# A change to a kernel

A Trainium2 kernel in Tile. Each change is traced through the code before it is run; then its result is given, and at the end why.

## The inputs

From the reference program:

~~~python
D_MODEL = 2048
BATCH = 1
SEQ = 256
DEPTH = 1
GRID_W = 64
CTX_LEN = 256
EPS = 1e-6
POOL_GROUPS = 4
POOL_WINDOWS = (2, 4, 8, 16)
POOL_W = D_MODEL // 2
POOL_GC = POOL_W // POOL_GROUPS
POOL_OUT = D_MODEL // POOL_GROUPS
FOUR_GROUPS = 4
FOUR_W = D_MODEL // 2
FOUR_GC = FOUR_W // FOUR_GROUPS
D_SSD = D_MODEL
HEAD_DIM = 64
SSD_HEADS = D_SSD // HEAD_DIM
SSD_GROUPS = 4
HEADS_PER_GROUP = SSD_HEADS // SSD_GROUPS
D_STATE = 128
CONV_W = 5
CHUNK = 128
D_FF = ((8 * D_MODEL // 3 + 255) // 256) * 256
XBC = D_SSD + 2 * SSD_GROUPS * D_STATE
SSD_IN = XBC + 2 * SSD_HEADS
Z_OFF = SSD_IN
POOL_OFF = Z_OFF + D_SSD
FOUR_OFF = POOL_OFF + POOL_W
GATE_OFF = FOUR_OFF + FOUR_W
N_IN = GATE_OFF + 3 * D_MODEL
kernel_name = "hybrid_pool_fourier_ssd_prefix_dit"
_drawn_inputs = setup_inputs
def setup_inputs(seed: int = 0) -> dict:
    key = jax.random.key(seed)
    ks = jax.random.split(key, 26)
    f32 = jnp.float32
    nrm = lambda k, shape, s: jax.random.normal(k, shape, f32) * s
    dt0 = jnp.exp(jax.random.uniform(ks[12], (DEPTH, 2, SSD_HEADS), f32, math.log(1e-3), math.log(1e-1)))
    return {
        "x": nrm(ks[0], (BATCH, SEQ, D_MODEL), 1.0),
        "c": nrm(ks[1], (BATCH, D_MODEL), 1.0),
        "ctx": nrm(ks[2], (BATCH, CTX_LEN, D_MODEL), 1.0),
        "c_ctx": nrm(ks[3], (D_MODEL,), 1.0),
        "w_ada": nrm(ks[4], (DEPTH, D_MODEL, 6 * D_MODEL), 0.5 * D_MODEL ** -0.5),
        "b_ada": nrm(ks[5], (DEPTH, 6 * D_MODEL), 0.01),
        "norm_mix_w": 1.0 + nrm(ks[6], (DEPTH, D_MODEL), 0.05),
        "norm_ffn_w": 1.0 + nrm(ks[7], (DEPTH, D_MODEL), 0.05),
        "w_in": nrm(ks[8], (DEPTH, D_MODEL, N_IN), D_MODEL ** -0.5),
        "conv_w": nrm(ks[9], (DEPTH, CONV_W, XBC), CONV_W ** -0.5),
        "conv_b": nrm(ks[10], (DEPTH, XBC), 0.01),
        "a_log": jnp.log(jax.random.uniform(ks[11], (DEPTH, 2, SSD_HEADS), f32, 1.0, 16.0)),
        "dt_bias": dt0 + jnp.log(-jnp.expm1(-dt0)),
        "d_skip": 1.0 + nrm(ks[13], (DEPTH, SSD_HEADS), 0.1),
        "ssd_norm_w": 1.0 + nrm(ks[14], (DEPTH, D_SSD), 0.05),
        "w_ssd_out": nrm(ks[15], (DEPTH, D_SSD, D_MODEL), D_SSD ** -0.5),
        "w_pool": nrm(ks[16], (DEPTH, POOL_GROUPS, POOL_GC, POOL_OUT), POOL_GC ** -0.5),
        "pool_scale": 1.0 + nrm(ks[17], (DEPTH, D_MODEL), 0.05),
        "w_fourier": nrm(ks[18], (DEPTH, FOUR_W, D_MODEL), FOUR_W ** -0.5),
        "w_out": nrm(ks[19], (DEPTH, D_MODEL, D_MODEL), D_MODEL ** -0.5),
        "w_ffn_gate": nrm(ks[20], (DEPTH, D_MODEL, D_FF), D_MODEL ** -0.5),
        "w_ffn_up": nrm(ks[21], (DEPTH, D_MODEL, D_FF), D_MODEL ** -0.5),
        "w_ffn_down": nrm(ks[22], (DEPTH, D_FF, D_MODEL), D_FF ** -0.5),
        "final_norm_w": 1.0 + nrm(ks[23], (D_MODEL,), 0.05),
    }
def setup_inputs(seed=0):
    import zlib
    import numpy as np
    out = dict(_drawn_inputs(seed))
    spreads = {}
    factors = {'ctx': 5.477,
     'c_ctx': 5.234,
     'b_ada': 4.558,
     'norm_mix_w': 3.438,
     'norm_ffn_w': 3.723,
     'conv_b': 59.61,
     'd_skip': 200.0,
     'ssd_norm_w': 23.834,
     'pool_scale': 6.794}
    for name, (base, spread) in spreads.items():
        noise = np.random.default_rng([zlib.crc32(name.encode()), seed]).standard_normal(out[name].shape)
        drawn = base * np.exp(spread * noise) if base else spread * noise
        out[name] = __import__('jax').numpy.asarray(drawn.astype(out[name].dtype))
    for name, factor in factors.items():
        out[name] = (out[name] * factor).astype(out[name].dtype)
    return out
~~~

## The kernel

This version passes the check below.

~~~python
from contextlib import ExitStack
import numpy as np
import concourse.bacc as bacc
import concourse.bass as bass
import concourse.tile as tile
from concourse import mybir
from concourse._compat import with_exitstack
from concourse.bass_utils import run_bass_kernel_spmd
F32 = mybir.dt.float32
F32R = mybir.dt.float32r
AF = mybir.ActivationFunctionType
ALU = mybir.AluOpType
P = 128
D = 2048
KT = D // P
SEQ = 256
CTX = 256
EPS = 1e-6
GRID_W = 64
POOL_WINDOWS = (2, 4, 8, 16)
HEADS = 32
HD = 64
XBC = 3072
B_OFF = 2048
C_OFF = 2560
DT_OFF = 3072
Z_OFF = 3136
POOL_OFF = 5184
FOUR_OFF = 6208
GATE_OFF = 7232
N_IN = 13376
D_FF = 5632
CH = 512
NFC = D_FF // CH
PP_C = 0
PP_NM = 32
PP_NF = 48
PP_BSHM = 64
PP_BSCM = 80
PP_BSHF = 96
PP_BSCF = 112
PP_CW = 128
PP_CB = 248
PP_DSK = 272
PP_SN = 288
PP_DTB = 304
PP_AL = 305
PP_N = 306
CC_LE = 0
CC_GT = 128
CC_GE = 256
CC_LT = 384
CC_ONE = 512
CC_ID = 640
CC_SEL = 768
CC_N = 770
WORK_AT = (0, 1, 8)
FETCH, STAGE, AT_W = 8, 1, 4
QR, QE = 4, 1
APART, APART2, TURNS0, TURNS1 = 3, 3, 1, 1
ORDER = "u P x0 c x1 u s0 x2 s1 z0 F x3 P z1 s2 p0 F z2 p1 f0 s3 z3 p2 f1 Y f2 p3 q0 f3 q1 q2 q3"
BG = {"x": 0.5, "z": 0.5, "u": 0.5, "p": 0.35, "F": 0.35, "f": 0.35, "q": 0.35, "s": 0.45}
@with_exitstack
def hybrid_block(ctx: ExitStack, tc, io):
    nc = tc.nc
    x, cx = io["x"], io["ctx"]
    w_ada, w_in = io["w_ada"], io["w_in"]
    V, S, T = nc.vector, nc.scalar, nc.tensor
    def pool(name, bufs, **kw):
        return ctx.enter_context(tc.tile_pool(name=name, bufs=bufs, **kw))
    cst = pool("cst", 1)
    wp = pool("wp", 4)
    hp = pool("hp", 30)
    qp = pool("qp", 8)
    psp = pool("psp", 4, space=bass.MemoryType.PSUM)
    in_order = tc.manual_schedule(engines={mybir.EngineType.SP})
    in_order.__enter__()
    names = [0]
    last = [None]
    def load(dst, src):
        with tc.issue_after(last[0].ins):
            nc.sync.dma_start(dst, src)
    def nm(s):
        names[0] += 1
        return f"{s}{names[0]}"
    def H(shape, dt=F32, nme="h"):
        return hp.tile(shape, dt, tag="H", name=nm(nme))
    def Q(shape, dt=F32, nme="q"):
        return qp.tile(shape, dt, tag="Q", name=nm(nme))
    def TB(shape, nme="t"):
        return H(shape, nme=nme)
    def acc(shape=(P, CH)):
        return psp.tile(list(shape), F32, tag="acc", name=nm("acc"))
    def aux(shape=(P, CH)):
        return psp.tile(list(shape), F32, tag="aux", name=nm("aux"))
    def C(shape, dt=F32, nme="c"):
        n = nm(nme)
        return cst.tile(shape, dt, tag=n, name=n)
    def split(hi, lo, src):
        S.copy(hi, src)
        V.tensor_tensor(lo, src, hi.bitcast(F32), ALU.subtract)
    def stage_raw(src, n=CH):
        raw = wp.tile([P, 2, n], F32, tag="raw", name=nm("raw"), bufs=4)
        last[0] = nc.sync.dma_start(raw, src)
        return raw
    def stage(src, n=CH, raw=None):
        raw = raw or stage_raw(src, n)
        hi = wp.tile([P, 2, n], F32R, tag="hi", name=nm("whi"), bufs=3)
        lo = wp.tile([P, 2, n], F32R, tag="lo", name=nm("wlo"), bufs=3)
        split(hi, lo, raw)
        return hi, lo
    def rows(w, k0, nk, c0, n):
        return w[k0 * P : (k0 + nk) * P, c0 : c0 + n].rearrange("(k p) n -> p k n", p=P)
    def mm3(out, ah, al, bh, bl, first, last):
        T.matmul(out, ah, bh, start=first, stop=False)
        T.matmul(out, ah, bl, start=False, stop=False)
        T.matmul(out, al, bh, start=False, stop=last)
    pp = C([P, PP_N], nme="pp")
    cc = C([P, CC_N], nme="cc")
    nc.sync.dma_start(pp, io["pp"])
    LE, GT = cc[:, CC_LE : CC_LE + P], cc[:, CC_GT : CC_GT + P]
    GE, LT = cc[:, CC_GE : CC_GE + P], cc[:, CC_LT : CC_LT + P]
    ONE, ID = cc[:, CC_ONE : CC_ONE + P], cc[:, CC_ID : CC_ID + P]
    SEL = cc[:, CC_SEL : CC_SEL + 2]
    eps = C([P, 1], nme="eps")
    V.memset(eps, EPS)
    eps4 = C([P, 1], nme="eps4")
    V.memset(eps4, 4 * EPS)
    tok = []
    for t in range(4):
        src = (x if t < 2 else cx)[(t % 2) * P : (t % 2 + 1) * P, :]
        halves = [H([P, 1024], nme="xt") for _ in range(2)]
        for i, h in enumerate(halves):
            nc.sync.dma_start(h, src[:, i * 1024 : (i + 1) * 1024])
        tok.append(halves)
        if t == 0:
            nc.sync.dma_start(cc, io["cc"])
    sil = C([P, 32], nme="sil")
    th = C([P, 32], nme="th")
    S.activation(th, pp[:, PP_C : PP_C + 32], AF.Tanh, scale=0.5)
    V.scalar_tensor_tensor(sil, th, 1.0, pp[:, PP_C : PP_C + 32], ALU.add, ALU.mult)
    V.tensor_scalar(sil, sil, 0.5, None, ALU.mult)
    stat = H([P, KT, 32], nme="stat")
    V.memset(stat, 0.0)
    for i in range(2):
        S.copy(stat[:, :, i], sil[:, 16 * i : 16 * i + 16])
    ones_r = C([P, P], F32R, nme="ones_r")
    strip0 = C([P, 64], nme="strip0")
    V.memset(strip0, 0.0)
    V.memset(strip0[:, 31:32], 1.0)
    strip = C([P, 64], F32R, nme="strip")
    S.copy(strip, strip0)
    gt_r = C([P, P], F32R, nme="gt_r")
    lt_r = C([P, P], F32R, nme="lt_r")
    cwh = C([P, 144], nme="cwh")
    V.tensor_scalar(cwh, pp[:, PP_CW : PP_CW + 144], 0.5, None, ALU.mult)
    xnT = [H([P, 2, CH], nme="xnT") for _ in range(8)]
    rst = C([P, 4], nme="rst")
    def scale_rows(t):
        r = rst[:, t : t + 1]
        ssq = C([P, 2], nme="ssq")
        for i in range(2):
            S.activation(H([P, 1024], nme="junk"), tok[t][i], AF.Square, accum_out=ssq[:, i : i + 1])
        V.tensor_tensor(r, ssq[:, 0:1], ssq[:, 1:2], ALU.add)
        S.activation(r, r, AF.Sqrt, bias=eps, scale=1.0 / D)
        V.reciprocal(r, r)
        for h in tok[t]:
            V.tensor_scalar(h, h, r, None, ALU.mult)
    def turn_in(t):
        for i in range(4):
            v = tok[t][i // 2][:, (i % 2) * CH : (i % 2 + 1) * CH]
            ps = aux([P, 2, 2, P])
            for k in range(4):
                T.transpose(ps[:, k // 2, k % 2, :], v[:, k * P : (k + 1) * P], ID)
            for k in range(2):
                dst = xnT[2 * i + k][:, :, t * P : (t + 1) * P]
                if i % 2:
                    V.tensor_copy(dst, ps[:, k])
                else:
                    S.copy(dst, ps[:, k])
    with tc.manual_schedule(engines={mybir.EngineType.PE, mybir.EngineType.DVE, mybir.EngineType.Activation}):
        S.activation(C([P, 1], nme="pre"), pp[:, 0:1], AF.Square)
        S.activation(C([P, 1], nme="pre"), eps, AF.Sqrt)
        for t in range(4):
            scale_rows(t)
            if t:
                turn_in(t - 1)
        turn_in(3)
        S.copy(ones_r, ONE)
        S.copy(gt_r, GT)
        S.copy(lt_r, LT)
    Am = C([P, KT, 2], nme="Am")
    Sm = C([P, KT, 2], nme="Sm")
    hh = [None] * 8
    hl = [None] * 8
    bacc_ = [acc() for _ in range(4)]
    xacc0 = [aux() for _ in range(2)]
    dtps = aux()
    raws, w_raw = [], []
    def fetch(upto):
        while len(raws) < min(upto, 64):
            j, i = len(raws) // 8, len(raws) % 8
            raws.append(H([P, 4, 256], nme="raw"))
            nc.sync.dma_start(raws[-1], rows(w_ada, 4 * (i % 4), 4, i // 4 * D + j * 256, 256))
    def modulation(j, work):
        ps = aux()
        def units(i):
            for _ in range(WORK_AT.count(i)):
                next(work, None)
        for i in range(8):
            if i == AT_W:
                w_raw.append([stage_raw(rows(w_in, 2 * j, 2, c0, n), n) for c0, n in ((B_OFF, CH), (0, 256))])
            fetch(8 * j + i + FETCH)
            p = i % 4
            o = slice(i // 4 * 256, (i // 4 + 1) * 256)
            for k in range(4):
                T.matmul(ps[32 * k : 32 * k + 32, o], stat[:, 4 * p + k, :], raws[8 * j + i][:, k, :],
                         start=p == 0, stop=p == 3)
            units(i)
        sb = Q([P, CH], nme="adasb")
        S.copy(sb, ps)
        units(8)
        for i in range(4):
            T.matmul(ps[:, 2 * i : 2 * i + 2], sb[:, i * P : (i + 1) * P], SEL, start=True, stop=True)
        k2 = slice(2 * j, 2 * j + 2)
        def col(o):
            return pp[:, o + 2 * j : o + 2 * j + 2].unsqueeze(2).to_broadcast([P, 2, 2])
        r = ps[:, 0:8].rearrange("p (a b) -> p a b", b=2)
        V.tensor_tensor(Sm[:, k2, :], r[:, 0:2], col(PP_BSHM), ALU.add)
        V.tensor_tensor(Am[:, k2, :], r[:, 2:4], col(PP_BSCM), ALU.add)
        V.scalar_tensor_tensor(Am[:, k2, :], Am[:, k2, :], 1.0, col(PP_NM), ALU.add, ALU.mult)
    def modulate(b):
        hh[b] = H([P, 2, CH], F32R, nme="hh")
        hl[b] = H([P, 2, CH], F32R, nme="hl")
        for k in range(2):
            kt = 2 * b + k
            for s in range(2):
                v = xnT[b][:, k, s * 256 : (s + 1) * 256]
                V.tensor_scalar(v, v, Am[:, kt, s : s + 1], Sm[:, kt, s : s + 1], ALU.mult, ALU.add)
            split(hh[b][:, k, :], hl[b][:, k, :], xnT[b][:, k, :])
    def project_bc(b):
        hi, lo = stage(None, CH, w_raw[b][0])
        xhi, xlo = stage(None, 256, w_raw[b][1])
        yield
        def part(out, h, l, cs):
            for k in range(2):
                kt = 2 * b + k
                mm3(out, h[:, k, cs], l[:, k, cs], hh[b][:, k, :], hl[b][:, k, :], kt == 0, kt == KT - 1)
        for ct in range(4):
            part(bacc_[ct], hi, lo, slice(ct * P, (ct + 1) * P))
            yield
        for k in range(2):
            kt = 2 * b + k
            w = dtp[kt // 8][:, kt % 8, :]
            T.matmul(dtps, w, hh[b][:, k, :], start=kt == 0, stop=False)
            T.matmul(dtps, w, hl[b][:, k, :], start=False, stop=kt == KT - 1)
        yield
        for ct in range(2):
            part(xacc0[ct], xhi, xlo, slice(ct * P, (ct + 1) * P))
            yield
    work = iter(())
    fetch(8)
    dtw = H([P, KT, 64], nme="dtw")
    nc.sync.dma_start(dtw, rows(w_in, 0, KT, DT_OFF, 64))
    dtp = [H([P, 8, P], F32R, nme="dtp") for _ in range(2)]
    for i in range(2):
        split(dtp[i][:, :, 0:64], dtp[i][:, :, 64:128], dtw[:, 8 * i : 8 * i + 8, :])
    for j in range(8):
        modulation(j, work)
        for _ in work:
            pass
        work = project_bc(j)
        if STAGE == 0:
            next(work)
        modulate(j)
        if STAGE == 1:
            next(work)
    for _ in work:
        pass
    in_order.__exit__(None, None, None)
    Af = C([P, KT], nme="Af")
    Sf = C([P, KT], nme="Sf")
    gm = [None] * 4
    gf = [None] * 4
    SH_F, SC_F, G_M, G_F = 6144, 8192, 4096, 10240
    def ada_rest(offs):
        for off in offs:
            for half in range(2):
                a = wp.tile([P, 1024], F32, tag="adacc", name=nm("adacc"), bufs=1)
                for kt in range(KT):
                    raw = wp.tile([P, 1024], F32, tag="raw", name=nm("raw"), bufs=4)
                    c0 = off + half * 1024
                    load(raw, w_ada[kt * P : (kt + 1) * P, c0 : c0 + 1024])
                    if kt == 0:
                        V.tensor_scalar(a, raw, sil[:, kt : kt + 1], None, ALU.mult)
                    else:
                        V.scalar_tensor_tensor(a, raw, sil[:, kt : kt + 1], a, ALU.mult, ALU.add)
                    yield
                hi = wp.tile([P, 1024], F32R, tag="hi", name=nm("whi"), bufs=3)
                lo = wp.tile([P, 1024], F32R, tag="lo", name=nm("wlo"), bufs=3)
                split(hi, lo, a)
                if off in (SC_F, SH_F):
                    ps = aux()
                    for i in range(8):
                        m = strip[:, 31 - i : 63 - i]
                        for j, part in enumerate((hi, lo)):
                            T.matmul(ps[0:32, 0:P], m, part[:, i * P : (i + 1) * P], start=i + j == 0, stop=i + j == 8)
                    sb = Q([P, P], nme="adasb")
                    S.copy(sb[0:32, :], ps[0:32, 0:P])
                    T.transpose(ps[:, P : P + 32], sb[0:32, :], ID[0:32, 0:32])
                    k8 = slice(8 * half, 8 * half + 8)
                    o = 8 * half + (PP_BSHF if off == SH_F else PP_BSCF)
                    dst = Sf if off == SH_F else Af
                    V.tensor_tensor(dst[:, k8], ps[:, P : P + 8], pp[:, o : o + 8], ALU.add)
                    if off == SC_F:
                        V.scalar_tensor_tensor(dst[:, k8], dst[:, k8], 1.0, pp[:, PP_NF + 8 * half : PP_NF + 8 * half + 8],
                                               ALU.add, ALU.mult)
                else:
                    dst = gm if off == G_M else gf
                    dst[2 * half] = dst[2 * half + 1] = H([P, 2, CH], nme="g")
                    for q in range(2):
                        n = 2 * half + q
                        cs = slice(q * CH, (q + 1) * CH)
                        bb = Q([P, CH], nme="bb")
                        load(bb, io["b_ada"][off + n * CH : off + (n + 1) * CH].partition_broadcast(P))
                        ps = aux()
                        T.matmul(ps, ones_r, hi[:, cs], start=True, stop=False)
                        T.matmul(ps, ones_r, lo[:, cs], start=False, stop=True)
                        V.tensor_tensor(dst[n][:, q, :], ps, bb, ALU.add)
    rest = ada_rest((SC_F, SH_F, G_M))
    owed = [0.0]
    def bg(n):
        owed[0] += n
        while owed[0] >= 1:
            owed[0] -= 1
            next(rest, None)
    def conv(dst, src, ct, ns):
        o = Q([P, ns, 256], nme="cv")
        w = [cwh[:, 5 * ct + k : 5 * ct + k + 1] for k in range(5)]
        S.activation(o, src, AF.Identity, bias=cwh[:, 120 + ct : 121 + ct], scale=w[2])
        for k in (1, 3, 0, 4):
            d = k - 2
            a, b = max(0, -d), 256 - max(0, d)
            V.scalar_tensor_tensor(o[:, :, a:b], src[:, :, a + d : b + d], w[k], o[:, :, a:b], ALU.mult, ALU.add)
        t = Q([P, ns, 256], nme="cvt")
        S.activation(t, o, AF.Tanh)
        V.scalar_tensor_tensor(dst, t, 1.0, o, ALU.add, ALU.mult)
    bin_ = [H([P, 2, 2, 256], nme="bin") for _ in range(2)]
    xin0 = H([P, 2, 2, 256], nme="xin")
    for ct in range(4):
        S.copy(bin_[ct // 2][:, ct % 2], bacc_[ct].rearrange("p (a b) -> p a b", a=2))
    for ct in range(2):
        S.copy(xin0[:, ct], xacc0[ct].rearrange("p (a b) -> p a b", a=2))
    def cs(ap):
        return ap[0:64, :]
    dd = H([P, 2, CH], nme="dd")
    v, av, e, z, z2, p_, = (Q([P, CH], nme="dt") for _ in range(6))
    S.copy(cs(v), dtps[64:128, :])
    V.scalar_tensor_tensor(cs(v), cs(dtps), pp[0:64, PP_DTB : PP_DTB + 1], cs(v), ALU.add, ALU.add)
    S.activation(cs(av), cs(v), AF.Abs)
    S.activation(cs(e), cs(av), AF.Exp, scale=-1.0)
    V.tensor_scalar(cs(z), cs(e), 2.0, None, ALU.add)
    V.reciprocal(cs(z), cs(z))
    V.tensor_tensor(cs(z), cs(z), cs(e), ALU.mult)
    V.tensor_tensor(cs(z2), cs(z), cs(z), ALU.mult)
    V.tensor_scalar(cs(p_), cs(z2), 1.0 / 15, None, ALU.mult)
    for n in (13, 11, 9, 7, 5, 3):
        V.scalar_tensor_tensor(cs(p_), cs(p_), 1.0 / n, cs(z2), ALU.add, ALU.mult)
    V.scalar_tensor_tensor(cs(p_), cs(p_), 1.0, cs(z), ALU.add, ALU.mult)
    V.tensor_scalar(cs(v), cs(v), 0.0, None, ALU.max)
    V.scalar_tensor_tensor(dd[0:64, 0, :], cs(p_), 2.0, cs(v), ALU.mult, ALU.add)
    an = C([P, 1], nme="an")
    S.activation(an[0:64, :], pp[0:64, PP_AL : PP_AL + 1], AF.Exp)
    V.tensor_scalar(an[0:64, :], an[0:64, :], -1.0, None, ALU.mult)
    V.tensor_scalar(dd[64:128, 0, :], dd[0:64, 0, :], an[0:64, :], None, ALU.mult)
    ddt = C([P, 4, P], nme="ddt")
    ps = aux()
    for t in range(4):
        T.transpose(ps[:, t * P : (t + 1) * P], dd[:, 0, t * P : (t + 1) * P], ID)
    S.copy(ddt.rearrange("p a b -> p (a b)"), ps)
    dah = C([P, 2, 64], F32R, nme="dah")
    dal = C([P, 2, 64], F32R, nme="dal")
    split(dah, dal, ddt[:, 0:2, 64:128])
    def daf(t):
        return ddt[:, t, 64:96]
    def dab(t):
        return ddt[:, t, 96:128]
    ps = aux([P, 12, 32])
    sums = [
        [(LE, daf(0))], [(LE, daf(1))], [(GE, dab(0))], [(GE, dab(1))],
        [(GT, daf(0))], [(LT, dab(1))],
        [(GT, daf(2)), (ONE, daf(3))], [(GT, daf(3))],
        [(LT, dab(2))], [(LT, dab(3)), (ONE, dab(2))],
        [(ONE, daf(0))], [(ONE, dab(1))],
    ]
    for i, terms in enumerate(sums):
        for q, (m, r) in enumerate(terms):
            T.matmul(ps[:, i, :], m, r, start=q == 0, stop=q == len(terms) - 1)
    ex = C([P, 12, 32], nme="ex")
    S.activation(ex, ps, AF.Exp)
    wl = C([P, 2, 32], nme="wl")
    V.tensor_tensor(wl[:, 0, :], ddt[:, 0, 0:32], ex[:, 4, :], ALU.mult)
    V.tensor_tensor(wl[:, 1, :], ddt[:, 1, 32:64], ex[:, 5, :], ALU.mult)
    wc = C([P, 2, 2, 32], nme="wc")
    V.tensor_tensor(wc[:, 0], ddt[:, 2:4, 0:32], ex[:, 6:8, :], ALU.mult)
    V.tensor_tensor(wc[:, 1], ddt[:, 2:4, 32:64], ex[:, 8:10, :], ALU.mult)
    BT = [H([P, 2, 2, 256], nme="BT") for _ in range(2)]
    CT = H([P, 4, 256], nme="CT")
    for ct in range(4):
        conv(BT[ct // 2][:, ct % 2], bin_[ct // 2][:, ct % 2], 16 + ct, 2)
    def bh(ap, n):
        return ap.unsqueeze(2).to_broadcast([P, ap.shape[1], n])
    def v8(ap):
        return ap.rearrange("p (h d) -> p h d", d=HD)
    y = [None] * 4
    def ssd(g, xs):
        hs = slice(8 * g, 8 * g + 8)
        Bl = BT[g // 2][:, g % 2, 0]
        Cg = CT[:, g, :]
        btk = Q([P, 4, P], nme="btk")
        ps = aux()
        for t in range(4):
            T.transpose(ps[:, t * P : (t + 1) * P], BT[g // 2][:, g % 2, t // 2, (t % 2) * P : (t % 2 + 1) * P], ID)
        S.copy(btk.rearrange("p a b -> p (a b)"), ps)
        xl = H([P, 2, CH], nme="xl")
        xwl = [None, None]
        xc = [[None, None], [None, None]]
        for t in range(4):
            ps = aux()
            for ct in range(4):
                T.transpose(ps[:, ct * P : (ct + 1) * P], xs[ct // 2][:, ct % 2, t // 2, (t % 2) * P : (t % 2 + 1) * P], ID)
            if t < 2:
                S.copy(xl[:, t, :], ps)
                xwl[t] = Q([P, CH], nme="xwl")
                V.tensor_tensor(v8(xwl[t]), v8(ps), bh(wl[:, t, hs], HD), ALU.mult)
            else:
                for d in range(2):
                    xc[d][t - 2] = Q([P, CH], nme="xc")
                    V.tensor_tensor(v8(xc[d][t - 2]), v8(ps), bh(wc[:, d, t - 2, hs], HD), ALU.mult)
        st = H([P, 2, CH], nme="st")
        st2 = H([P, 2, CH], nme="st2")
        for d in range(2):
            ps = aux()
            for t in range(2):
                T.matmul(ps, btk[:, 2 + t, :], xc[d][t], start=t == 0, stop=t == 1)
            S.copy(st[:, d, :], ps)
            ps = aux()
            T.matmul(ps, btk[:, d, :], xwl[d], start=True, stop=True)
            V.tensor_tensor(v8(st2[:, d, :]), v8(st[:, d, :]), bh(ex[:, 10 + d, hs], HD), ALU.mult)
            V.tensor_tensor(st2[:, d, :], st2[:, d, :], ps, ALU.add)
        y[g] = H([P, 2, CH], nme="y")
        for t in range(2):
            pf = aux()
            T.matmul(pf, Cg[:, t * P : (t + 1) * P], (st if t == 0 else st2)[:, 0, :], start=True, stop=True)
            pb = aux()
            T.matmul(pb, Cg[:, t * P : (t + 1) * P], (st2 if t == 0 else st)[:, 1, :], start=True, stop=True)
            V.tensor_tensor(v8(y[g][:, t, :]), v8(pf), bh(ex[:, t, hs], HD), ALU.mult)
            tmp = Q([P, CH], nme="yo")
            V.tensor_tensor(v8(tmp), v8(pb), bh(ex[:, 2 + t, hs], HD), ALU.mult)
            V.tensor_tensor(y[g][:, t, :], y[g][:, t, :], tmp, ALU.add)
        cbf = Q([P, 2, P], nme="cbf")
        cbb = Q([P, 2, P], nme="cbb")
        ps = aux([P, 2, P])
        for t in range(2):
            T.matmul(ps[:, t, :], Bl[:, t * P : (t + 1) * P], Cg[:, t * P : (t + 1) * P], start=True, stop=True)
        V.tensor_tensor(cbf, ps, LE.unsqueeze(1).to_broadcast([P, 2, P]), ALU.mult)
        V.tensor_tensor(cbb, ps, GE.unsqueeze(1).to_broadcast([P, 2, P]), ALU.mult)
        for b in range(2):
            h0 = 8 * g + 4 * b
            yps = aux([P, 2, 256])
            for t in range(2):
                seg = aux([P, 4, P])
                n = 0
                for d, (m, r) in enumerate(((gt_r, LE), (lt_r, GE))):
                    for a in (dah, dal):
                        rh = qp.tile([P, 4, P], F32R, tag="R", name=nm("rh"), bufs=QR)
                        av = a[:, t, 32 * d + h0 : 32 * d + h0 + 4].bitcast(F32)
                        if a is dah:
                            for i in range(4):
                                S.activation(rh[:, i, :], r, AF.Copy, scale=av[:, i : i + 1])
                        else:
                            V.tensor_tensor(rh, bh(av, P), r.unsqueeze(1).to_broadcast([P, 4, P]), ALU.mult)
                        T.matmul(seg, m, rh, start=n == 0, stop=n == 3)
                        n += 1
                E = qp.tile([P, 4, P], F32, tag="E", name=nm("E"), bufs=QE)
                S.activation(E, seg, AF.Exp)
                W = qp.tile([P, 4, P], F32, tag="W", name=nm("W"), bufs=QE)
                for i in range(4):
                    S.activation(W[:, i, :], cbf[:, t, :], AF.Copy, scale=ddt[:, t, h0 + i : h0 + i + 1])
                    V.scalar_tensor_tensor(W[:, i, :], cbb[:, t, :], ddt[:, t, 32 + h0 + i : 33 + h0 + i], W[:, i, :],
                                           ALU.mult, ALU.add)
                V.tensor_tensor(W, W, E, ALU.mult)
                for i in range(4):
                    h = 4 * b + i
                    T.matmul(yps[(h % 2) * 64 : (h % 2) * 64 + 64, i // 2, t * P : (t + 1) * P],
                             xl[:, t, h * HD : (h + 1) * HD], W[:, i, :], start=True, stop=True)
            yT = Q([P, 2, 256], nme="yT")
            for i in range(2):
                ct = 4 * g + 2 * b + i
                V.scalar_tensor_tensor(yT[:, i, :], xs[b][:, i, 0, :], pp[:, PP_DSK + ct : PP_DSK + ct + 1],
                                       yps[:, i, :], ALU.mult, ALU.add)
            ps = aux([P, 2, 256])
            for t in range(2):
                for i in range(2):
                    T.transpose(ps[:, t, i * P : (i + 1) * P], yT[:, i, t * P : (t + 1) * P], ID)
            yv = y[g][:, :, 256 * b : 256 * b + 256]
            V.tensor_tensor(yv, yv, ps, ALU.add)
    lh, ll = [], []
    def h_op(kt, t):
        s = slice(t * P, (t + 1) * P)
        if len(lh) < 4:
            return hh[kt // 2][:, kt % 2, s], hl[kt // 2][:, kt % 2, s]
        return lh[kt // 4][:, kt % 4, s], ll[kt // 4][:, kt % 4, s]
    def proj(w, k0, nk, c0, op, nbg=0):
        ps = [acc(), acc()]
        for p in range(nk // 2):
            hi, lo = stage(rows(w, k0 + 2 * p, 2, c0, CH))
            for t in range(2):
                for k in range(2):
                    kt = 2 * p + k
                    ah, al = op(kt, t)
                    mm3(ps[t], ah, al, hi[:, k, :], lo[:, k, :], kt == 0, kt == nk - 1)
            bg(nbg)
        return ps
    zss = C([P, 8], nme="zss")
    def project_z(g):
        ps = proj(w_in, 0, KT, Z_OFF + g * CH, h_op, BG["z"])
        zz = H([P, 2, CH], nme="zz")
        for t in range(2):
            th_ = Q([P, CH], nme="zt")
            S.activation(th_, ps[t], AF.Tanh, scale=0.5)
            V.scalar_tensor_tensor(zz[:, t, :], th_, 1.0, ps[t], ALU.add, ALU.mult)
        return zz
    xs_of = [None] * 4
    def project_x(g):
        cts = (2, 3) if g == 0 else range(4)
        xacc = {ct: acc() for ct in cts}
        for b in range(8):
            c0, n = (256, 256) if g == 0 else (g * CH, CH)
            hi, lo = stage(rows(w_in, 2 * b, 2, c0, n), n)
            for ct in cts:
                for k in range(2):
                    kt = 2 * b + k
                    o = (ct - cts[0]) * P
                    cs_ = slice(o, o + P)
                    mm3(xacc[ct], hi[:, k, cs_], lo[:, k, cs_], hh[b][:, k, :], hl[b][:, k, :], kt == 0, kt == KT - 1)
            if g == 3:
                if b % 2 == 0:
                    lh.append(H([P, 4, 256], F32R, nme="lh"))
                    ll.append(H([P, 4, 256], F32R, nme="ll"))
                k2 = slice(2 * (b % 2), 2 * (b % 2) + 2)
                S.copy(lh[-1][:, k2, :], hh[b][:, :, 0:256].bitcast(F32))
                V.tensor_copy(ll[-1][:, k2, :], hl[b][:, :, 0:256].bitcast(F32))
            bg(BG["x"])
        xs = [H([P, 2, 2, 256], nme="xs") for _ in range(2)]
        for ct in range(4):
            if ct in cts:
                b = Q([P, 2, 256], nme="xin")
                S.copy(b, xacc[ct].rearrange("p (a b) -> p a b", a=2))
            else:
                b = xin0[:, ct]
            conv(xs[ct // 2][:, ct % 2], b, 4 * g + ct, 2)
        xs_of[g] = xs
    def gate_y(g):
        zz = project_z(g)
        for t in range(2):
            V.tensor_tensor(y[g][:, t, :], y[g][:, t, :], zz[:, t, :], ALU.mult)
            junk = Q([P, CH], nme="junk")
            S.activation(junk, y[g][:, t, :], AF.Square, accum_out=zss[:, 2 * g + t : 2 * g + t + 1])
    u_pool = []
    def project_u():
        c = len(u_pool)
        ps = proj(w_in, 0, KT, POOL_OFF + c * CH, h_op, BG["u"])
        uu = H([P, 2, CH], nme="u")
        for t in range(2):
            S.copy(uu[:, t, :], ps[t])
        u_pool.append(uu)
    def project_c():
        cin = H([P, 4, 256], nme="cin")
        cacc = [acc([P, 2, 256]) for _ in range(2)]
        for b in range(8):
            hi, lo = stage(rows(w_in, 2 * b, 2, C_OFF, CH))
            for ct in range(4):
                out = cacc[ct // 2][:, ct % 2]
                for k in range(2):
                    kt = 2 * b + k
                    cs_ = slice(ct * P, (ct + 1) * P)
                    T.matmul(out, hi[:, k, cs_], hh[b][:, k, 0:256],
                             start=kt == 0 and ct % 2 == 0, stop=False, skip_group_check=True)
                    T.matmul(out, hi[:, k, cs_], hl[b][:, k, 0:256],
                             start=False, stop=False, skip_group_check=True)
                    T.matmul(out, lo[:, k, cs_], hh[b][:, k, 0:256],
                             start=False, stop=kt == KT - 1 and ct % 2 == 1, skip_group_check=True)
            bg(BG["z"])
        for i in range(2):
            S.copy(cin[:, 2 * i : 2 * i + 2, :], cacc[i])
        for ct in range(4):
            conv(CT[:, ct : ct + 1, :], cin[:, ct : ct + 1, :], 20 + ct, 1)
    def pair_op(ph, pl):
        def op(kt, t):
            s = slice(t * P, (t + 1) * P)
            return ph[kt // 4][:, kt % 4, s], pl[kt // 4][:, kt % 4, s]
        return op
    def gate(i, n):
        ps = proj(w_in, 0, KT, GATE_OFF + i * D + n * CH, h_op, BG["pfq"[i]])
        out = []
        for t in range(2):
            g = Q([P, CH], nme="gt")
            S.activation(g, ps[t], AF.Tanh, scale=0.5)
            out.append(g)
        return out
    merged = [None] * 4
    def merge(n, gt, ps, scale=None):
        new = merged[n] is None
        if new:
            merged[n] = H([P, 2, CH], nme="mg")
        for t in range(2):
            m = merged[n][:, t, :]
            o = m if new and scale is None else gt[t]
            V.scalar_tensor_tensor(o, gt[t], 1.0, ps[t], ALU.add, ALU.mult)
            if scale is not None:
                V.tensor_tensor(m if new else o, o, scale, ALU.mult)
            if not new:
                V.tensor_tensor(m, m, gt[t], ALU.add)
    yh, yl = [], []
    def norm_y():
        S.activation(zss, zss, AF.Sqrt, bias=eps4, scale=1.0 / CH)
        V.reciprocal(zss, zss)
        for g in range(4):
            for t in range(2):
                V.tensor_scalar(y[g][:, t, :], y[g][:, t, :], zss[:, 2 * g + t : 2 * g + t + 1], None, ALU.mult)
            yh.append(H([P, 4, 256], F32R, nme="yh"))
            yl.append(H([P, 4, 256], F32R, nme="yl"))
            for i in range(2):
                ps = aux([P, 2, 256])
                for k in range(2):
                    c = 2 * i + k
                    for t in range(2):
                        T.transpose(ps[:, k, t * P : (t + 1) * P], y[g][:, t, c * P : (c + 1) * P], ID)
                    w = pp[:, PP_SN + 4 * g + c : PP_SN + 4 * g + c + 1]
                    S.activation(yh[g][:, c, :], ps[:, k, :], AF.Copy, scale=w)
                    V.scalar_tensor_tensor(yl[g][:, c, :], ps[:, k, :], w, yh[g][:, c, :].bitcast(F32),
                                           ALU.mult, ALU.subtract)
    def ssd_out(n):
        gt = gate(2, n)
        merge(n, gt, proj(io["w_ssd_out"], 0, KT, n * CH, pair_op(yh, yl), BG["q"]))
    dh, dl = [], []
    def pool_in():
        c = len(dh)
        tb = TB([P, 2, 2, 256])
        load(tb, io["ptab"][:, 2 * c : 2 * c + 2])
        dh.append(H([P, 4, 256], F32R, nme="dh"))
        dl.append(H([P, 4, 256], F32R, nme="dl"))
        for i in range(2):
            ps = aux([P, 2, 256])
            for k in range(2):
                for t in range(2):
                    cc_ = 2 * i + k
                    T.matmul(ps[:, k, :], u_pool[c][:, t, cc_ * P : (cc_ + 1) * P], tb[:, i, t, :], start=t == 0, stop=t == 1)
            split(dh[c][:, 2 * i : 2 * i + 2, :], dl[c][:, 2 * i : 2 * i + 2, :], ps)
    def pool_out(n):
        gt = gate(0, n)
        def op(kt, t):
            s = slice(t * P, (t + 1) * P)
            return dh[n // 2][:, 2 * (n % 2) + kt, s], dl[n // 2][:, 2 * (n % 2) + kt, s]
        psc = Q([P, CH], nme="psc")
        load(psc, io["pool_scale"][n * CH : (n + 1) * CH].partition_broadcast(P))
        merge(n, gt, proj(io["w_pool"][n], 0, 2, 0, op), psc)
    tabs = []
    fh, fl = [], []
    def fourier_in():
        c = len(fh)
        ps = proj(w_in, 0, KT, FOUR_OFF + c * CH, h_op, BG["F"])
        u = H([P, 2, CH], nme="u")
        for t in range(2):
            S.copy(u[:, t, :], ps[t])
        if c == 0:
            tabs.extend((TB([P, 2, 256]), TB([P, 2, 2, 256])))
            load(tabs[0], io["ftab1"])
            load(tabs[1], io["ftab2"])
        t1, t2 = tabs
        fh.append(H([P, 4, 256], F32R, nme="fh"))
        fl.append(H([P, 4, 256], F32R, nme="fl"))
        for gi in range(2):
            pq = Q([P, 2, 256], nme="pq")
            ps = aux([P, 2, 256])
            for k in range(2):
                for t in range(2):
                    ck = 2 * gi + k
                    T.matmul(ps[:, k, :], u[:, t, ck * P : (ck + 1) * P], t1[:, t, :], start=t == 0, stop=t == 1)
            S.copy(pq, ps)
            f = Q([P, 2, 256], nme="f")
            for o in range(2):
                pc = aux()
                for k in range(2):
                    T.matmul(pc[:, 0:129], t2[:, k, 0, o * P : (o + 1) * P], pq[:, k, 0:129], start=k == 0, stop=k == 1)
                for k in range(2):
                    T.matmul(pc[:, 129:256], t2[:, k, 1, o * P : (o + 1) * P], pq[:, k, 129:256], start=k == 0, stop=k == 1)
                sq = Q([P, 256], nme="sq")
                S.copy(sq[:, 0:127], pc[:, 129:256])
                V.tensor_tensor(f[:, o, 1:128], pc[:, 1:128], sq[:, 0:127], ALU.subtract)
                V.tensor_tensor(f[:, o, 255:128:-1], pc[:, 1:128], sq[:, 0:127], ALU.add)
                S.copy(f[:, o, 0:129:128], pc[:, 0:129:128])
            split(fh[c][:, 2 * gi : 2 * gi + 2, :], fl[c][:, 2 * gi : 2 * gi + 2, :], f)
    def fourier_out(n):
        gt = gate(1, n)
        merge(n, gt, proj(io["w_fourier"], 0, 8, n * CH, pair_op(fh, fl), BG["f"]))
    for step in ORDER.split():
        n = int(step[1:] or 0)
        {
            "c": lambda n: project_c(),
            "u": lambda n: project_u(),
            "x": project_x,
            "s": lambda n: ssd(n, xs_of[n]),
            "z": gate_y,
            "P": lambda n: pool_in(),
            "p": pool_out,
            "F": lambda n: fourier_in(),
            "f": fourier_out,
            "Y": lambda n: norm_y(),
            "q": ssd_out,
        }[step[0]](n)
    def to_feature(chunks, scale=None, colscale=None):
        oh, ol = [], []
        for ch in chunks:
            h, l = H([P, 4, 256], F32R, nme="fth"), H([P, 4, 256], F32R, nme="ftl")
            for i in range(2):
                ps = aux([P, 2, 256])
                for k in range(2):
                    for t in range(2):
                        c = 2 * i + k
                        T.transpose(ps[:, k, t * P : (t + 1) * P], ch[:, t, c * P : (c + 1) * P], ID)
                s2 = slice(2 * i, 2 * i + 2)
                S.activation(h[:, s2, :], ps, AF.Copy, scale=scale)
                V.scalar_tensor_tensor(l[:, s2, :], ps, scale, h[:, s2, :].bitcast(F32), ALU.mult, ALU.subtract)
            oh.append(h)
            ol.append(l)
        return oh, ol
    for _ in rest:
        pass
    mh, ml = to_feature(merged, 0.5)
    x1 = []
    xss = C([P, 2, 4], nme="xss")
    h2h = [None] * 4
    h2l = [None] * 4
    def preload_sqrt(dep):
        j = C([P, 1], nme="pre")
        S.activation(j, dep, AF.Sqrt)
    def rstd(ss, n):
        r = C([P, n], nme="r")
        V.tensor_reduce(r, ss, mybir.AxisListType.X, ALU.add)
        S.activation(r, r, AF.Sqrt, bias=eps, scale=1.0 / D)
        V.reciprocal(r, r)
        return r
    def norm_ffn(t):
        if t == 0:
            preload_sqrt(xss[:, 0, 0:1])
        r = rstd(xss[:, t, :], 1)
        dg = Q([P, P], nme="dg")
        V.tensor_scalar(dg, ID, r, None, ALU.mult)
        if t == 0:
            for n in range(4):
                h2h[n], h2l[n] = H([P, 4, 256], F32R, nme="h2h"), H([P, 4, 256], F32R, nme="h2l")
        def turn(n):
            ps = aux([P, 4, P])
            hf = Q([P, 4, P], nme="h2")
            for c in range(4):
                T.matmul(ps[:, c, :], x1[n][:, t, c * P : (c + 1) * P], dg, start=True, stop=True)
            for c in range(4):
                kt = 4 * n + c
                V.tensor_scalar(hf[:, c, :], ps[:, c, :], Af[:, kt : kt + 1], Sf[:, kt : kt + 1], ALU.mult, ALU.add)
            o = slice(t * P, (t + 1) * P)
            split(h2h[n][:, :, o], h2l[n][:, :, o], hf)
        return turn
    for n in range(4):
        xr = TB([P, 2, CH])
        load(xr, x[:, n * CH : (n + 1) * CH].rearrange("(t p) n -> p t n", p=P))
        x1.append(H([P, 2, CH], nme="x1"))
        def residual(t, ps, n=n, xr=xr):
            xo = x1[n]
            V.tensor_tensor(xo[:, t, :], ps, gm[n][:, n % 2, :], ALU.mult)
            V.tensor_tensor(xo[:, t, :], xo[:, t, :], xr[:, t, :], ALU.add)
            junk = Q([P, CH], nme="junk")
            S.activation(junk, xo[:, t, :], AF.Square, accum_out=xss[:, t, n : n + 1])
        if n < 3:
            ps = proj(io["w_out"], 0, KT, n * CH, pair_op(mh, ml))
            for t in range(2):
                residual(t, ps[t])
    def stage_h(w, p, c0):
        raw = wp.tile([P, 2, CH], F32, tag="raw", name=nm("raw"), bufs=4)
        hi, lo = H([P, 2, CH], F32R, nme="hhi"), H([P, 2, CH], F32R, nme="hlo")
        last[0] = nc.sync.dma_start(raw, rows(w, 2 * p, 2, c0, CH))
        split(hi, lo, raw)
        return hi, lo
    def mm_of(ps, op):
        def mm(t, p, w):
            for k in range(2):
                ah, al = op(2 * p + k, t)
                mm3(ps[t], ah, al, w[0][:, k, :], w[1][:, k, :], p + k == 0, p == 7 and k == 1)
        return mm
    in_order = tc.manual_schedule(engines={mybir.EngineType.PE})
    in_order.__enter__()
    ps = [acc(), acc()]
    mm = mm_of(ps, pair_op(mh, ml))
    n_o = 8 - APART
    for p in range(n_o):
        w = stage(rows(io["w_out"], 2 * p, 2, 3 * CH, CH))
        for t in range(2):
            mm(t, p, w)
    held = []
    for p in range(n_o, 8):
        held.append(stage_h(io["w_out"], p, 3 * CH))
        mm(0, p, held[-1])
    residual(0, ps[0])
    turn0 = norm_ffn(0)
    turns = [lambda n=n: turn0(n) for n in range(4)]
    for p in range(n_o, 8):
        mm(1, p, held[p - n_o])
        if p >= 8 - TURNS0:
            turns.pop(0)()
    residual(1, ps[1])
    turn1 = norm_ffn(1)
    for f in turns:
        f()
    pg0 = [acc(), acc()]
    mm = mm_of(pg0, pair_op(h2h, h2l))
    held = []
    turns = [lambda n=n: turn1(n) for n in range(4)]
    for p in range(APART2):
        held.append(stage(rows(io["w_ffn_gate"], 2 * p, 2, 0, CH)))
        mm(0, p, held[-1])
        if p >= APART2 - TURNS1:
            turns.pop(0)()
    for p in range(APART2):
        if turns:
            turns.pop(0)()
        mm(1, p, held[p])
    for p in range(APART2, 8):
        w = stage(rows(io["w_ffn_gate"], 2 * p, 2, 0, CH))
        for t in range(2):
            mm(t, p, w)
    in_order.__exit__(None, None, None)
    ah, al = [None] * NFC, [None] * NFC
    def gate_up(n):
        nonlocal rest
        if n == 0:
            rest = ada_rest((G_F,))
        pg = pg0 if n == 0 else proj(io["w_ffn_gate"], 0, KT, n * CH, pair_op(h2h, h2l), BG["s"])
        a = []
        for t in range(2):
            s = Q([P, CH], nme="sg")
            S.activation(s, pg[t], AF.Tanh, scale=0.5)
            V.scalar_tensor_tensor(s, s, 1.0, pg[t], ALU.add, ALU.mult)
            a.append(s)
        pu = proj(io["w_ffn_up"], 0, KT, n * CH, pair_op(h2h, h2l), BG["s"])
        for t in range(2):
            V.tensor_tensor(a[t], a[t], pu[t], ALU.mult)
        h, l = H([P, 4, 256], F32R, nme="ah"), H([P, 4, 256], F32R, nme="al")
        for i in range(2):
            ps = aux([P, 2, 256])
            for k in range(2):
                c = 2 * i + k
                for t in range(2):
                    T.transpose(ps[:, k, t * P : (t + 1) * P], a[t][:, c * P : (c + 1) * P], ID)
            s2 = slice(2 * i, 2 * i + 2)
            S.activation(h[:, s2, :], ps, AF.Copy, scale=0.5)
            V.scalar_tensor_tensor(l[:, s2, :], ps, 0.5, h[:, s2, :].bitcast(F32), ALU.mult, ALU.subtract)
        ah[n], al[n] = h, l
    oss = C([P, 2, 5], nme="oss")
    def add_down(ps, n, t):
        tmp = Q([P, CH], nme="dn")
        V.tensor_tensor(tmp, ps, gf[n][:, n % 2, :], ALU.mult)
        V.tensor_tensor(x1[n][:, t, :], x1[n][:, t, :], tmp, ALU.add)
    def down(n0, n1):
        for n in range(4):
            ps = proj(io["w_ffn_down"], 4 * n0, 4 * (n1 - n0), n * CH, pair_op(ah[n0:n1], al[n0:n1]))
            for t in range(2):
                add_down(ps[t], n, t)
    done = 0
    for a, b in ((0, 4), (4, 8), (8, 10)):
        while done < b + 1:
            gate_up(done)
            done += 1
        down(a, b)
    pieces = []
    for n in range(4):
        for p in range(2):
            raw = wp.tile([P, 2, CH], F32, tag="raw", name=nm("raw"), bufs=4)
            hi, lo = H([P, 2, CH], F32R, nme="dhi"), H([P, 2, CH], F32R, nme="dlo")
            last[0] = nc.sync.dma_start(raw, rows(io["w_ffn_down"], 40 + 2 * p, 2, n * CH, CH))
            split(hi, lo, raw)
            pieces.append((hi, lo))
    fw = []
    for i in range(2):
        f = TB([P, 2, CH])
        load(f.rearrange("p a b -> p (a b)"), io["final_norm_w"][i * 1024 : (i + 1) * 1024].partition_broadcast(P))
        fw.append(f)
    op = pair_op(ah[10:11], al[10:11])
    xo = []
    for t in range(2):
        for n in range(4):
            for i, cs in enumerate((slice(0, CH),) if n < 3 else (slice(0, 256), slice(256, CH))):
                ps = acc((P, cs.stop - cs.start))
                for p in range(2):
                    hi, lo = pieces[2 * n + p]
                    for k in range(2):
                        kt = 2 * p + k
                        mm3(ps, *op(kt, t), hi[:, k, cs], lo[:, k, cs], kt == 0, kt == 3)
                v = x1[n][:, t, cs]
                tmp = Q([P, CH], nme="dn")
                V.tensor_tensor(tmp[:, cs], ps, gf[n][:, n % 2, cs], ALU.mult)
                V.tensor_tensor(v, v, tmp[:, cs], ALU.add)
                junk = Q([P, CH], nme="junk")
                S.activation(junk[:, cs], v, AF.Square, accum_out=oss[:, t, n + i : n + i + 1])
            if t + n == 0:
                preload_sqrt(oss[:, 0, 0:1])
            if n < 2:
                if t == 0:
                    xo.append(H([P, 2, CH], nme="xo"))
                V.tensor_tensor(xo[n][:, t, :], x1[n][:, t, :], fw[n // 2][:, n % 2, :], ALU.mult)
        r = rstd(oss[:, t, :], 1)
        for n in range(4):
            v = (xo + x1[2:])[n][:, t, :]
            if n < 2:
                S.activation(v, v, AF.Copy, scale=r)
            else:
                V.scalar_tensor_tensor(v, v, r, fw[1][:, n % 2, :], ALU.mult, ALU.mult)
            nc.sync.dma_start(io["out"][t * P : (t + 1) * P, n * CH : (n + 1) * CH], v)
def _shape_tables():
    k = np.arange(P)
    le = (k[:, None] <= k[None, :]).astype(np.float32)
    ge = (k[:, None] >= k[None, :]).astype(np.float32)
    sel = np.zeros((P, 2), np.float32)
    sel[0::32, 0] = 1
    sel[1::32, 1] = 1
    cc = np.concatenate([le, 1 - le, ge, 1 - ge, np.ones((P, P), np.float32), np.eye(P, dtype=np.float32), sel], 1)
    def box(n, w):
        m = np.zeros((n, n))
        for i in range(n):
            a, b = max(0, i - w // 2), min(n, i + (w - w // 2))
            m[i, a:b] = 1.0 / (b - a)
        return m
    tabs = []
    for w in POOL_WINDOWS:
        m = np.kron(box(SEQ // GRID_W, w), box(GRID_W, w)) - np.eye(SEQ)
        tabs.append(m.T.reshape(2, P, SEQ).transpose(1, 0, 2))
    ptab = np.stack(tabs, 1)
    ang = 2 * np.pi * ((np.arange(256)[:, None] * np.arange(256)[None, :]) % 256) / 256.0
    cos, sin = np.cos(ang) / 16, np.sin(ang) / 16
    f1 = np.concatenate([cos[:, 0:129], sin[:, 1:128]], 1).reshape(2, P, 256).transpose(1, 0, 2)
    f2 = np.stack([cos, sin], 1).reshape(2, P, 2, 256).transpose(1, 0, 2, 3)
    return [np.ascontiguousarray(a, dtype=np.float32) for a in (cc, ptab, f1, f2)]
def kernel(x, c, ctx, c_ctx, w_ada, b_ada, norm_mix_w, norm_ffn_w, w_in, conv_w, conv_b, a_log, dt_bias, d_skip,
           ssd_norm_w, w_ssd_out, w_pool, pool_scale, w_fourier, w_out, w_ffn_gate, w_ffn_up, w_ffn_down,
           final_norm_w):
    def arr(a):
        return np.asarray(a)
    def col(a):
        return arr(a).reshape(-1, P).T
    def col64(a):
        return np.concatenate([arr(a).reshape(64, 1), np.zeros((64, 1), np.float32)], 0)
    b = arr(b_ada).reshape(6, D)
    cw = arr(conv_w).reshape(5, 24, P).transpose(2, 1, 0).reshape(P, 120)
    pp = np.concatenate([
        col(c), col(c_ctx), col(norm_mix_w), col(norm_ffn_w), col(b[0]), col(b[1]), col(b[3]), col(b[4]),
        cw, col(conv_b), col(np.repeat(arr(d_skip).reshape(-1), HD)), col(ssd_norm_w), col64(dt_bias), col64(a_log),
    ], 1)
    cc, ptab, f1, f2 = _shape_tables()
    arrays = {
        "x": arr(x).reshape(SEQ, D),
        "ctx": arr(ctx).reshape(CTX, D),
        "pp": np.ascontiguousarray(pp),
        "cc": cc,
        "ptab": ptab,
        "ftab1": f1,
        "ftab2": f2,
        "b_ada": arr(b_ada).reshape(-1),
        "pool_scale": arr(pool_scale).reshape(-1),
        "final_norm_w": arr(final_norm_w).reshape(-1),
        "w_ada": arr(w_ada)[0],
        "w_in": arr(w_in)[0],
        "w_ssd_out": arr(w_ssd_out)[0],
        "w_pool": arr(w_pool)[0],
        "w_fourier": arr(w_fourier)[0],
        "w_out": arr(w_out)[0],
        "w_ffn_gate": arr(w_ffn_gate)[0],
        "w_ffn_up": arr(w_ffn_up)[0],
        "w_ffn_down": arr(w_ffn_down)[0],
    }
    nc = bacc.Bacc("TRN2", target_bir_lowering=False, num_devices=1)
    io = {n: nc.dram_tensor(n, a.shape, F32, kind="ExternalInput").ap() for n, a in arrays.items()}
    io["out"] = nc.dram_tensor("out", (SEQ, D), F32, kind="ExternalOutput").ap()
    with tile.TileContext(nc, schedule_with_timeline_sim=False) as tc:
        hybrid_block(tc, io)
    if not nc.is_finalized():
        nc.finalize()
    r = run_bass_kernel_spmd(nc, [arrays], core_ids=[0])
    return r.results[0]["out"].reshape(1, SEQ, D)
~~~

## The check

Each version is built for the chip and then run in the instruction-level simulator with its race detector on. The run must end, and the outputs must be finite and agree with the reference within bounds. A version can fail by a data race, a semaphore race, a deadlock, NaN or inf, wrong values, a read of memory that it has not written, or a refusal by the build. The simulator fills memory that was never written with NaN and refuses most reads of bytes that still belong to an earlier tile. Tile gives a tile its slot at its first write; tiles of one tag take their slots in the order in which the code first writes them, while other ready work may be reordered; a deadlock over slots is found when the kernel is built.

## Change 1, to the kernel above

~~~diff
--- before.py
+++ after.py
@@ -70,7 +70,7 @@
         return ctx.enter_context(tc.tile_pool(name=name, bufs=bufs, **kw))
     cst = pool("cst", 1)
     wp = pool("wp", 4)
-    hp = pool("hp", 30)
+    hp = pool("hp", 28)
     qp = pool("qp", 8)
     psp = pool("psp", 4, space=bass.MemoryType.PSUM)
     in_order = tc.manual_schedule(engines={mybir.EngineType.SP})
~~~

### Trace

1. The diff has one hunk. `hp = pool("hp", 30)` becomes `pool("hp", 28)`. It touches the tag "H", the only tag drawn from hp: every `H(...)` and `TB(...)` tile. No shape, index, PSUM tag or semaphore is edited.

2. Space. An H tile has at most 1024 fp32 per partition (`[P, 2, CH]`, `[P, 4, 256]`, `[P, KT, 64]`), or 4 KiB. The pool shrinks from 120 to 112 KiB, so no space refusal can arise. What remains is whether 28 live tiles suffice wherever the code holds tiles at once.

3. Start. Are 28 slots enough through the modulation loop?
 - Tokens take 8, `stat` 1, `xnT` 8, and the junk tiles are short-lived: about 19.
 - After `turn_in(3)` the tokens are dead: `stat` 1, `xnT` 8, `fetch(8)` 8, `dtw` 1, `dtp` 2, making 20.
 - At j = 0, `modulate(0)` adds `hh`/`hl`: `dtw` is dead after its splits, 19 + 2 = 21.
 - At j = 6, `fetch(8*j+i+FETCH)` leaves raws 56..63 (8). hh/hl of 0..5 are 12, `xnT[6..7]` 2, `stat` 1, `dtp` 2: 25. `modulate(6)` adds 2, making 27.
 - At j = 7 no raws are left: 14 + 1 + 2 + 2, plus `stat` at most.
 The peak of 27 fits.

4. Between the loop and ORDER. hh/hl hold 16; `bin_` 2, `xin0` 1, `dd` 1 and `BT` 2 give 22. `bin_` is dead after `conv(BT...)` and `dd` after its transposes. Remaining: 16 + BT 2 + xin0 1 = 19. This fits.

5. ORDER, step by step, counting live H tiles.
 - `u`: `uu` makes 20.
 - `P`: `tb`, `dh`, `dl` make 23. `tb` and `uu` die, leaving 21; `dh[0]`, `dl[0]` wait for `pool_out` at `p0`.
 - `x0`: two `xs` make 23; `xin0` dies, 22.
 - `c`: `cin` 23, `CT` 24; `cin` dies, 23.
 - `x1`: two `xs` make 25.
 - `u`: a second `uu` makes 26, read only by the second `P`, which stands after `x3`.
 So `s0` begins with 16 hh/hl, 2 BT, 1 CT, 2 dh/dl, 4 xs and 1 u: 26.

6. Inside `ssd(0)`: `xl` is the 27th tile, `st` the 28th. The next first write is `V.tensor_tensor(v8(st2[:, d, :]), v8(st[:, d, :]), ...)`, the 29th. With 30 slots, `st2` takes slot 29 and `y[0]` slot 30. With 28, `st2` must wait for a release.

7. Can any of the 28 be released without `st2`?
 - hh/hl: read by `project_x(2)`, `project_z(0)`, `fourier_in` and `project_x(3)`. `project_x(2)` needs two new `xs` tiles of the same tag, which come after `st2` in first-write order, so the later readers cannot all finish.
 - `BT`, `CT`: read by ssd 1 to 3. `xs_of[1]` is read by ssd 1. All come later and need later H tiles.
 - `dh`/`dl` wait for `p0`, after the blocked `xs` and `lh` tiles. The second `u` waits for the second `P`, which must first write a `tb`.
 - `st`: last read by the matmul `(st2 if t == 0 else st)[:, 1, :]` at t = 1, whose "aux" tile follows one that reads `st2`.

8. Could `xl` or `xs_of[0]` go early, as `xl`'s readers (the `yps` matmuls) use no value of `st2`? Those matmuls write "aux" tiles, 4 slots, first written in code order. The tile `pb` at t = 0 reads `st2[:, 1, :]`, so it cannot be written, and every later aux tile (`cbf`'s `ps`, `yps`, `seg`) queues behind it. The `xwl` products also sit in aux tiles until `V.tensor_tensor(st2[:, d, :], ..., ps, ALU.add)`. So `yps` is never written, `xl` keeps its slot, and `xs_of[0]`, read with `yps`, keeps its own.

9. Background work: `ada_rest((SC_F, SH_F, G_M))` makes H tiles only under G_M, past 80 of its steps; about 20 have been issued by `s0`. It neither adds to nor relieves the count.

10. Weighing. `st2` waits for a slot whose every holder is released only by work behind `st2`. The cycle rests on tile lifetimes and first-write order, not on timing, so it holds on every schedule. Nothing computes wrong values first, since slots are waited for, not overwritten. The forecast is a deadlock over slots, found when the kernel is built.

Verdict before the run: it deadlocks (chance of passing: 4 in 100).

### Result

The version deadlocked.

~~~text
DeadlockException: Deadlock detected!
Tile rh488_2662 (needed by I-2663, InstActivation from kernel.py::480) is waiting for a slot of tag 'R' of pool 'qp' (bufs=4); all of that tag's slots are held by rh481_2627, rh482_2633, rh483_2636, rh484_2642.
Tile st2464_2584 (needed by I-2591, InstTensorTensor from kernel.py::449) is waiting for a slot of tag 'H' of pool 'hp' (bufs=28); all of that tag's slots are held by BT238_1338, BT239_1339, CT240_1340, dh283_1542, dl284_1543, hh110_499, hh128_619, hh146_739, hh164_859, hh182_979, hh200_1099, hh211_1205, hh92_379, hl111_500, hl129_620, hl147_740, hl165_860, hl183_980, hl201_1100, hl212_1206, hl93_380, st463_2583, u449_2538, xl452_2548, xs317_1716, xs318_1717, xs400_2307, xs401_2308.
Tile acc622_3331 (needed by I-3339, InstMatmult from kernel.py::115) is waiting for a slot of tag 'acc' of pool 'psp' (bufs=4); all of that tag's slots are held by acc513_2785, acc514_2786, acc515_2787, acc516_2788.
Tile whi635_3392 (needed by I-3394, InstTensorCopy from kernel.py::100) is waiting for a slot of tag 'hi' of pool 'wp' (bufs=3); all of that tag's slots are held by whi625_3335, whi628_3353, whi632_3374.
Tile raw648_3468 (needed by I-3469, InstDMACopy from kernel.py::104) is waiting for a slot of tag 'raw' of pool 'wp' (bufs=4); all of that tag's slots are held by raw634_3390, raw638_3411, raw641_3429, raw645_3450.
If the tiles on a line above must be live at the same time, raise bufs= for their tag or give some of them another tag.
  line 993, in kernel: with tile.TileContext(nc, schedule_with_timeline_sim=False) as tc:
~~~

## Trying a fix

Trace steps 5 to 8 already found it: `st2464_2584` is the 29th tile of tag 'H' against bufs=28, while `u449` and `xs400`/`xs401` are held early. The repair tried here makes `ORDER` hold fewer tiles through `s0`, and equally through `s1` and `F`, which the first deadlock hides.

~~~diff
--- before.py
+++ after.py
@@ -59,5 +59,5 @@
 QR, QE = 4, 1
 APART, APART2, TURNS0, TURNS1 = 3, 3, 1, 1
-ORDER = "u P x0 c x1 u s0 x2 s1 z0 F x3 P z1 s2 p0 F z2 p1 f0 s3 z3 p2 f1 Y f2 p3 q0 f3 q1 q2 q3"
+ORDER = "u P x0 c s0 x1 s1 x2 z0 x3 u P F z1 s2 p0 F z2 p1 f0 s3 z3 p2 f1 Y f2 p3 q0 f3 q1 q2 q3"
 BG = {"x": 0.5, "z": 0.5, "u": 0.5, "p": 0.35, "F": 0.35, "f": 0.35, "q": 0.35, "s": 0.45}
 @with_exitstack
~~~

In program order `s0` starts from 23 tiles and peaks at 27; `s1` starts from 24 and peaks at 28. `x3` starts from 24, then turns 16 `hh`/`hl` into 8 `lh`/`ll`, leaving 18 before `u P F`. Later steps keep their old counts. The tail is tight: `x1` 4, `gf` 2, `ah`/`al` 2, pieces 16, `fw` 2, `xo` 2 make exactly 28. The values are unchanged; a miscount is the main risk. Chance of passing: 89 in 100.

The patched version passed the check.

The run confirms that the new `ORDER` fits 28 'H' slots (no chip run was made). It does not show that `s1` and `F` would have jammed; those rest on the counts. The patch cures the fault for the check and keeps the change whole. It gives up early places for `x1`, `x2`, `F` and the second `u`, and their possible overlap. The first `u P` could also have moved later.

## Why change 1 failed

The deciding rule is the check's own: a tile takes its slot at its first write, and tiles of one tag are first written in code order. So a blocked `st2` also holds back every later 'H' tile on which the holders' last readers depend. Before the change, `pool("hp", 30)` protected these lines: with 28 tiles held, `st2` still found the 29th slot.

On a chip. The build stops while the instructions are being ordered, so no program exists and nothing reaches a chip.

The trace in hindsight. Steps 5 to 8 decided it, and their count at `s0` holds.

Step 3 is false in its counts. "raws 56..63 (8)" at j = 6: `fetch(8 * j + i + FETCH)` with i = 7 asks up to 63, so raws 56..62 (7) remain before `modulate(6)`. The step also counts both `dtp` tiles at j = 6 and j = 7, but `w = dtp[kt // 8][:, kt % 8, :]` reads `dtp[0]` only for b up to 3, so one of the two is dead by then. The moment at j = 6 holds 23 + 2 = 25, not "27". Because of the raws alone, "19 + 2 = 21" at `modulate(0)` is 18 + 2 = 20. Raw 63 is asked for at j = 7, i = 0, where 8 raws, 14 `hh`/`hl`, `xnT[7]`, `stat` and `dtp[1]` are live, 25 in all, so the peak is 25 and the conclusion that it fits stands.

Steps 5 and 7 stop short in naming only `p0` for `dh[0]` and `dl[0]`: `pool_out` reads `dh[n // 2]`, so `p1` reads them last, which only lengthens the hold. Step 9's counts hold: about 20 background steps by `s0`, `H` tiles past 80. The failing run settles step 8's question whether `xl` or `xs_of[0]` could go early: both were still held. The patched version passes with the same 28 slots, so the number alone was not too small; it was too small for that order of steps.

To carry over. When a change lowers a pool's `bufs`, list the tiles of that tag live at the busiest step, including those held for steps much later in the order, and check that the next first write finds a free slot, or one whose holder can be released without waiting on it.
